# A change to a kernel

A Trainium2 kernel in raw Bass. Each change is traced through the code before it is run; then its result is given, and at the end why.

## The inputs

From the reference program:

~~~python
D_MODEL = 1024
BATCH = 1
SEQ = 256
DEPTH = 2
MEM_LEN = 256
EPS = 1e-6
Q_BLOCK = 128
A_HEADS = 8
A_QK_DIM = 64
A_V_DIM = 2 * A_QK_DIM
A_WIDTH = A_HEADS * A_V_DIM
B_WIDTH = D_MODEL // 2
CONV_W = 3
C_HEADS = 12
C_DIM = 128
C_WIDTH = C_HEADS * C_DIM
X_HEADS = 4
X_DIM = 128
X_WIDTH = X_HEADS * X_DIM
EVEN_MIX = A_WIDTH + B_WIDTH + X_WIDTH
ODD_MIX = C_WIDTH + X_WIDTH
EVEN_IN = 4 * A_WIDTH + 4 * B_WIDTH + 2 * X_WIDTH
ODD_IN = 4 * C_WIDTH + C_HEADS + 2 * X_WIDTH
DEPTH_2 = 1
GRID_W = 64
CTX_LEN = 256
HEAD_DIM = 64
ATTN_HEADS = 8
ATTN_KV_HEADS = 2
GQA_GROUP = ATTN_HEADS // ATTN_KV_HEADS
RET_HEADS = 8
ATTN_WIDTH = ATTN_HEADS * HEAD_DIM
KV_WIDTH = ATTN_KV_HEADS * HEAD_DIM
RET_WIDTH = RET_HEADS * HEAD_DIM
MIX_WIDTH = ATTN_WIDTH + RET_WIDTH
IN_PROJ_WIDTH = ATTN_WIDTH + 2 * KV_WIDTH + 4 * RET_WIDTH
FFN_HIDDEN = -(-8 * D_MODEL // (3 * 256)) * 256
N_MOD = 6
QBLOCK = 128
RET_CHUNK = 128
ROPE_BASE = 10000.0
ATTN_SCALE = HEAD_DIM ** -0.5
def setup_inputs(seed=0):
    out = dict(first_inputs(seed))
    for name, value in second_inputs(seed + 1).items():
        if name != "x":
            out[name + "_2"] = value
    return out
def setup_inputs(seed=0):
    import zlib
    import numpy as np
    out = dict(_drawn_inputs(seed))
    spreads = {}
    factors = {'e_norm_g': 3.112,
     'e_a_q_norm_g': 8.0,
     'e_a_k_norm_g': 8.0,
     'e_a_out_norm_g': 7.789,
     'e_b_conv_b': 8.0,
     'e_x_q_norm_g': 8.0,
     'e_x_k_norm_g': 8.0,
     'e_mem_norm_g': 8.0,
     'o_norm_g': 8.0,
     'o_c_q_norm_g': 8.0,
     'o_c_k_norm_g': 8.0,
     'o_x_q_norm_g': 8.0,
     'o_x_k_norm_g': 8.0,
     'o_mem_norm_g': 8.0,
     'g_post_mix_2': 200.0,
     'g_pre_ffn_2': 86.31,
     'g_post_ffn_2': 190.879,
     'q_norm_g_2': 64.0,
     'k_norm_g_2': 64.0,
     'ctx_2': 3.382,
     'c_ctx_2': 3.86,
     'b_mod_2': 8.0,
     'g_pre_mix_2': 8.0,
     'ret_decay_fwd_2': 8.0,
     'ret_decay_bwd_2': 8.0}
    for name, (base, spread) in spreads.items():
        noise = np.random.default_rng([zlib.crc32(name.encode()), seed]).standard_normal(out[name].shape)
        drawn = base * np.exp(spread * noise) if base else spread * noise
        out[name] = __import__('jax').numpy.asarray(drawn.astype(out[name].dtype))
    for name, factor in factors.items():
        out[name] = (out[name] * factor).astype(out[name].dtype)
    return out
~~~

## The kernel

This version passes the check below. Parts that the changes do not touch are left out, as marked.

~~~python
import math
from contextlib import ExitStack
import numpy as np
import concourse.bass as bass
from concourse import mybir
F32 = mybir.dt.float32
F32R = mybir.dt.float32r
ACT = mybir.ActivationFunctionType
ALU = mybir.AluOpType
AX = mybir.AxisListType
P = 128
D = 1024
T = 256
NT = T // P
KT = D // P
CW = 512
SUBK = 2
RAWK = 4
RAW_SLOTS, SPLIT_SLOTS, LEAD = 3, 4, 3
EPS = 1e-6
LAM_INIT = 0.8 - 0.6 * math.exp(-0.3 * 0)
FFN = 2816
EVEN_Y, ODD_Y, MIX_Y = 2048, 2048, 1024
BIG = -1e30
ROW = dict(e_norm=0, e_mem=8, o_norm=16, o_mem=24, pre_mix=32, pre_ffn=40, b_mod=48, c=96, c_ctx=104,
           conv_w=112, conv_b=124)
ROW2 = dict(aq=0, ak=1, aon=2, exq=3, exk=4, cq=5, ck=6, oxq=7, oxk=8)
CONST = {}
def constants():
# ... lines 30 to 39 left out
    at, out = 0, []
# ... lines 41 to 44 left out
    first = np.concatenate(out, axis=1)
# ... lines 46 to 55 left out
    return first, ret, np.ascontiguousarray(np.concatenate([cc, ss], axis=1))
class Step:
    def __init__(self, kind, panel=None, sub=None, h=None, src=None, dst=None, waits=(), xn=None, ready=None,
                 key=None, scale=None, bias=None, half=None, tile=None, gs=None, c=None, h_evac=None, gate=None,
# ... lines 60 to 66 stand in the diff
        self.tile, self.gs, self.c, self.h_evac, self.gate = tile, gs, c, h_evac, gate
        self.gate_tile, self.tiles, self.prev_s, self.part = gate_tile, tiles, prev_s, part
        self.what, self.after, self.rows, self.chunk, self.u, self.ctx = what, after, rows, chunk, u, ctx
        self.prev, self.mod_read, self.bias_done, self.which, self.mod_sb = prev, mod_read, bias_done, which, mod_sb
# ... lines 71 to 76 stand in the diff
class Sub:
    def __init__(self, i, panel, k0, nk, first, last, waits):
        self.i, self.panel, self.k0, self.nk, self.waits = i, panel, k0, nk, waits
        self.first, self.last = first, last
# ... lines 81 to 84 left out
    def __init__(self, type, g, j, tile, ready, gain=None, rows=None, part=0, base=0, kT_sb=None):
        self.type, self.g, self.j, self.tile, self.ready = type, g, j, tile, ready
# ... lines 87 to 90 left out
class Plan:
    def __init__(self):
        self.steps = []
        self.count = {}
        self.subs = []
        self.busy = {}
        self.acc_uses = 0
        self.src = {}
# ... lines 99 to 106 left out
    def tick(self, st, *names):
        for n in names:
            self.count[n] = self.count.get(n, 0) + 1
            st.on[n] = self.count[n]
    def step(self, kind, **kw):
        st = Step(kind, **kw)
        self.steps.append(st)
        return st
    def uses(self, st, bank, by):
        st.free[bank] = self.busy.get(bank)
        self.busy[bank] = (by, st.on[by])
    def next_acc(self, st, by):
        st.acc = self.acc_uses % 2
        st.free["acc"] = self.busy.get(("acc", st.acc))
        self.busy[("acc", st.acc)] = (by, st.on[by])
        self.acc_uses += 1
    def panel(self, w, col, ncols, src, evac, orient="tok", kts=KT, opened=False, order=None, put_off=False, **kw):
        pan = Panel(w, col, ncols, src, orient, kts)
        ev = Step("evac_" + evac, panel=pan, **kw)
# ... lines 126 to 132 stand in the diff
                 "mix": ("sq_ready", "sq_ready", "v_evac", "v_evac"), "ffa": ("tanh_ready", "gate_ready"), "ffb": ("ytmp_ready", "yhi_ready", "y_ready")}
        frees = {"norm": "qk_evac", "copy": "v_evac", "gate": "gate_ready", "conv_h": "v_evac", "conv_c": "conv_u",
                 "conv_b": "v_evac", "conv_z": "gate_ready", "resid": "resid_done", "forget": "forget_in",
                 "rope": "rope_done", "normrope": "norm_mid", "ctxkv": "v_evac", "latkv": "v_evac",
                 "mix": "v_evac", "ffa": "gate_ready", "ffb": "ytmp_ready"}
        pan.ev, pan.ticks, pan.frees = ev, ticks[evac], frees[evac]
        pan.acc = self.acc_uses % 2
        pan.free_acc = self.busy.get(("acc", pan.acc))
        self.acc_uses += 1
        pan.done = 0
        pan.put_off = put_off
        if not opened:
            for a, b in order or [(0, kts)]:
                self.parts(pan, a, b)
        return ev
    def parts(self, pan, first, end):
        for k0 in range(first, end, SUBK):
            nk = min(SUBK, end - k0)
            first = pan.done == 0
            pan.done += nk
            waits = []
# ... lines 154 to 160 stand in the diff
            self.subs.append(sub)
            self.steps.append(Step("sub", sub=sub))
            if sub.last:
                ev = pan.ev
                ev.done, ev.acc = len(self.subs), pan.acc
                self.tick(ev, *pan.ticks)
# ... lines 167 to 173 stand in the diff
                    self.put_off.append(ev)
                    if ev.kind == "evac_rope":
                        self.put_off.append(Step("late_half", first=ev))
# ... lines 177 to 188 left out
    def at(self, pos, make, rank=0):
        self.later.setdefault(max(pos, self.pos), []).append((rank, len(self.steps), make))
    def run_due(self, pos):
        for _, _, make in sorted(self.later.pop(pos, []), key=lambda x: x[0]):
            make()
# ... lines 194 to 212 stand in the diff
        self.heads += 1
        self.pending[h.g] = self.pending.get(h.g, 0) + 1
        kind = h.type
# ... lines 216 to 259 left out
        def due(at, make, rank=0):
# ... lines 261 to 327 left out
        for half in range(2):
            self.at(pos, lambda half=half: make(half))
    def residual(self):
        return [(n, self.count[n]) for n in ("resid_done", "post_done") if n in self.count]
    def load(self, what, after=0, rows=0):
        st = self.step("load", what=what, after=after, rows=rows)
        self.tick(st, "loaded_" + what)
        return st
    def mod(self, pos, chunk, ctx=False, gate=False):
# ... lines 337 to 343 left out
        def out():
# ... lines 345 to 348 left out
            st = self.step("mod_out", chunk=chunk, ctx=ctx, gate=gate, mod_read=self.count["mod_read"],
                           bias_done=self.count.get("bias_done", 0))
# ... lines 351 to 357 left out
def make_plan(stop=None):
    pl = Plan()
    def heads(kind, g, evs, base, n, tile0, gap=4, **kw):
        ready = [(s, e.on[s]) for e in evs for s in ("qk_evac", "v_evac") if s in e.on]
        for j in range(n):
            pl.head(Head(kind, g, j, tile0 + j, ready, **kw), base, gap)
# ... lines 364 to 378 stand in the diff
           pl.panel(W, 1536, CW, "x", "norm", gs=64, dst=("g1", 1)),
           pl.panel(W, 2560, CW, "x", "copy", dst=("g1", 2))]
# ... lines 381 to 385 left out
    evs = [pl.panel(W, 6144, CW, "x", "norm", gs=128, dst=("g0", 0)),
           pl.panel("e_w_mem_kv", 0, CW, "side", "norm", gs=128, dst=("g0", 1)),
           pl.panel("e_w_mem_kv", CW, CW, "side", "copy", dst=("g0", 2))]
# ... lines 389 to 395 stand in the diff
    pl.panel(W, 5120, CW, "x", "conv_b", "col")
    ev = pl.panel(W, 5632, CW, "x", "conv_z", "col", tile=8)
    st = pl.step("conv", gate=ev.on["gate_ready"], v_evac=pl.count["v_evac"])
# ... lines 399 to 414 stand in the diff
    pl.panel(W, 6144, 12, "x", "forget")
    pl.step("forget_log")
    def forget_sum():
        st = pl.step("forget_sum")
# ... lines 419 to 424 left out
    for g in range(3):
# ... lines 426 to 432 left out
        if g == 2:
            st = pl.norm_rows("g2", "g2", ("loaded_ctx", 16))
            pl.step("rope_tables")
# ... lines 436 to 443 stand in the diff
            pl.tick(s, "rows_in", "mask0", "mask1")
            masked["mask1"] = s.on["mask1"]
# ... lines 446 to 454 left out
    outs = [pl.panel("o_w_out", c * CW, CW, "y", "resid", kts=ODD_Y // P, c=c, opened=True) for c in range(2)]
# ... lines 456 to 458 left out
    if stop == 2:
        pl.flush()
# ... lines 461 to 470 stand in the diff
    v_evac = pl.count["v_evac"]
    def ctx_state():
        st = pl.step("ctx_state", v_evac=v_evac)
# ... lines 474 to 485 left out
        st = pl.step("gqa_kT", ready=[("rope_done", lat.on["rope_done"])])
# ... lines 487 to 498 left out
    outs = [pl.panel("w_out_2", c * CW, CW, "y", "mix", kts=MIX_Y // P, c=c, which=0, mod_sb=pl.count["mod_sb"],
# ... lines 500 to 505 left out
    ret_out()
    for o in outs:
# ... lines 508 to 522 stand in the diff
        slot = (j // CW) % 2
# ... lines 524 to 532 stand in the diff
def retention(pl, rq, pos):
    ready = [("rope_done", rq[1].on["rope_done"]), ("v_evac", rq[2].on["v_evac"])]
    turned, queries, scores, out = {}, {}, {}, {}
    def ret_q():
        st = pl.step("ret_q", rope_done=pl.count["rope_done"])
# ... lines 538 to 558 left out
        st = pl.step("ret_norm", half=half, ret_sb=pl.count["ret_sb"])
# ... lines 560 to 562 left out
        st = pl.step("ret_out", half=half, gate_ready=pl.gated[4])
# ... lines 564 to 580 left out
    for st in steps:
# ... lines 582 to 585 left out
        for n, kind, x in held:
# ... lines 587 to 602 left out
def finish(pl):
# ... lines 604 to 611 left out
    for st in pl.steps:
# ... lines 613 to 623 left out
    for st in out:
# ... lines 625 to 637 left out
            st.raw = mod_load
            st.raw.read = ("mod_read", st.on["mod_read"])
    pl.steps, pl.raws = out, raws
# ... lines 641 to 653 stand in the diff
    pl = make_plan(stop)
    ctx = ExitStack()
    with ctx:
# ... lines 657 to 666 left out
        xhi, xlo = (sb(n, [P, KT, T], F32R) for n in ("xhi", "xlo"))
        side_at = place[0]
        shi = sb("shi", [P, KT, T], F32R)
        slo_at = place[0]
        slo = sb("slo", [P, KT, T], F32R)
# ... lines 672 to 675 left out
        g2 = sb("g2", [P, 3072])
        zhi = sb("zhi", [P, 6, T], F32R, at=g2_at)
        zlo = sb("zlo", [P, 6, T], F32R, at=g2_at + 6 * T * 4)
        g0, g1 = sb("g0", [P, 3072]), sb("g1", [P, 3072])
        gates = sb("gates", [P, 16, T])
        h_res = sb("h_res", [P, NT, D])
# ... lines 682 to 685 left out
        scr = sb("scr", [P, 1024])
# ... lines 687 to 696 left out
        cols = sb("cols", [P, P + 9])
# ... lines 698 to 701 left out
        modc = sb("modc", [P, 2, 48])
        mcol = {n: sb("mc_" + n, [P, 8]) for n in ("mix_A", "ctx_A", "ffn_A")}
        small = sb("small", [P, 9, 16])
        half_neg = sb("half_neg", [P, 16])
        mixsq = sb("mixsq", [P, 2, NT])
# ... lines 707 to 724 left out
        rows_of = {"g0": g0[:, 0:2048].rearrange("p (t d) -> p t d", t=NT), "h": h_res[:, :, :],
                   "g2": g2[:, 0:2048].rearrange("p (t d) -> p t d", t=NT),
                   "gates": gflat[:, 0:2048].rearrange("p (t d) -> p t d", t=NT)}
# ... lines 728 to 744 left out
        acc = ctx.enter_context(nc.psum_tensor("acc", [P, 4, CW], F32))
# ... lines 746 to 748 left out
        S = {n: ctx.enter_context(nc.semaphore(n)) for n in SEMS}
        def acc2(a, n=CW):
            return acc[:, 2 * a:2 * a + 2, 0:n]
        def acct(a, n=4):
            return acc[:, 2 * a:2 * a + 2, :].rearrange("p b (c t) -> p (b c) t", t=T)[:, 0:n, :]
# ... lines 754 to 759 left out
        def y_part(k0, n, lo, p0=0, p1=P):
            t = ((yhi, zhi), (ylo, zlo))[lo][k0 >= 16]
            return t[p0:p1, k0 % 16:k0 % 16 + n, :]
        def scale_cols(key):
            if isinstance(key, int):
                return cols[:, key:key + 8]
            return {"mix_A": mcol["mix_A"][:, :], "ctx_A": mcol["ctx_A"][:, :], "ffn_A": mcol["ffn_A"][:, :],
                    "mix_B": modc[:, 0, 0:8], "ctx_B": modc[:, 1, 0:8], "ffn_B": modc[:, 0, 24:32]}[key]
# ... lines 768 to 773 left out
        def _(sp):
            for t in range(NT):
                sp.dma_start(rows_of["g0"][:, t, :], w["x"][0, t * P:(t + 1) * P, :]).then_inc(S[f"loaded_x{t}"], 16)
            for r in pl.raws:
# ... lines 778 to 780 left out
                src = w[r.w][r.row:r.row + r.nk * P, r.col:r.col + r.ncols].rearrange("(k p) n -> p k n", p=P)
# ... lines 782 to 791 left out
        def _(pe):
            mm, tr = nc.tensor.matmul, nc.tensor.transpose
            def wait(pair):
                if pair:
                    pe.wait_ge(S[pair[0]], pair[1])
            def sub(st):
                s, pan = st.sub, st.sub.panel
# ... lines 799 to 803 left out
                if pan.orient == "tok":
                    for t in range(NT):
                        o = acc[:, 2 * pan.acc + t, 0:pan.ncols]
                        for k in range(s.nk):
                            hi, lo = operand(pan.src, s.k0 + k)
                            a, z = s.first and k == 0, s.last and k == s.nk - 1
                            hi, lo = hi[:, t * P:(t + 1) * P], lo[:, t * P:(t + 1) * P]
# ... lines 811 to 813 left out
                else:
                    for c in range(pan.ncols // P):
                        o = acct(pan.acc)[:, c, :]
                        for k in range(s.nk):
                            hi, lo = operand(pan.src, s.k0 + k)
# ... lines 819 to 824 left out
            def setup(st):
                pe.wait_ge(S["loaded_rows"], 16 * 3)
                tr(tp[:, 0:P], rows1, ident)
# ... lines 828 to 838 stand in the diff
                h = st.h
                wait(st.free["tp"])
                for pair in h.ready:
                    wait(pair)
# ... lines 843 to 848 left out
            def scores(st):
                h = st.h
                pe.wait_ge(S["qkT_sb"], st.qkT_sb)
                for b in h.banks:
                    wait(st.free[b])
# ... lines 854 to 1033 left out
        def _(act):
# ... lines 1035 to 1043 left out
            def wait(pair):
                if pair and pair[1] > 0:
                    act.wait_ge(S[pair[0]], pair[1])
            def link(ins):
                chain[0] += 1
                ins.then_inc(S["act_chain"], 1)
                act.wait_ge(S["act_chain"], chain[0])
            def raises(ins, st, name):
                ins.then_inc(S[name], 1)
            def stat(st, i):
                return small[:, 3 * (st.on["rstd_ready"] % 3) + i, :]
            def before_squares(st):
                wait(("ms_ready", st.on["ms_ready"] - 1))
                wait(st.free["scr"])
            def squares(st, parts):
                for t, x in enumerate(parts):
                    ins = f(scr[:, 0:x.shape[1]], x, ACT.Square, accum_out=stat(st, 0)[:, t:t + 1])
                    if t + 1 < len(parts):
                        link(ins)
                ins.then_inc(S["sq_ready"], 1)
            def setup_gains(st):
                act.wait_ge(S["lam_in"], 1)
                f(small[:, 2, 14:16], small[:, 2, 12:14], ACT.Exp).then_inc(S["lam_exp"], 1)
                act.wait_ge(S["cols_sb"], 1)
                f(scol[:, :], cols[:, ROW["c"]:ROW["c"] + 16], ACT.Tanh, scale=0.5).then_inc(S["tanh_c"], 1)
                act.wait_ge(S["gains_ready"], 1)
            def split(st):
                s = st.sub
                raw_wait(act, s.raw)
                if s.i >= SPLIT_SLOTS:
                    act.wait_ge(S["sub_done"], s.i - SPLIT_SLOTS + 1)
                n = s.panel.ncols
# ... lines 1076 to 1102 stand in the diff
                f(scr[:, :].rearrange("p (t n) -> p t n", t=NT), acc2(st.acc), ACT.Square).then_inc(S["sq_ready"], 1)
            def evac_copy(st):
                act.wait_ge(S["sub_done"], st.done)
                if st.dst == ("g2", 2):
                    wait(("cum_out", 16))
                nc.scalar.copy(grp(*st.dst).rearrange("p (t n) -> p t n", t=NT), acc2(st.acc)).then_inc(S["v_evac"], 1)
            def evac_gate(st):
                act.wait_ge(S["sub_done"], st.done)
                n = st.panel.ncols // P
                f(gates[:, st.tile:st.tile + n, :], acct(st.acc, n), ACT.Tanh, scale=0.5).then_inc(S["tanh_ready"], 1)
            def evac_conv_h(st):
                act.wait_ge(S["sub_done"], st.done)
                nc.scalar.copy(g2[:, 0:1024].rearrange("p (c t) -> p c t", t=T), acct(st.acc)).then_inc(S["v_evac"], 1)
            def evac_conv_b(st):
                act.wait_ge(S["sub_done"], st.done)
# ... lines 1118 to 1239 left out
            def evac_mix(st):
                act.wait_ge(S["sub_done"], st.done)
                wait(st.free["scr"])
                f(scr[:, 0:CW], acc2(st.acc)[:, 0, :], ACT.Square, accum_out=mixsq[:, st.c, 0:1])\
                    .then_inc(S["sq_ready"], 1)
                wait(("v_evac", st.on["v_evac"] - 1))
                wait(("sq_ready", st.on["sq_ready"] - 1))
                f(scr[:, 0:CW], acc2(st.acc)[:, 1, :], ACT.Square, accum_out=mixsq[:, st.c, 1:2])\
                    .then_inc(S["sq_ready"], 1)
            def evac_ffb(st):
# ... lines 1250 to 1253 left out
            does = {"setup_gains": setup_gains, "split": split, "rows_norm": rows_norm, "rows_T": rows_T,
                    "evac_norm": evac_norm, "evac_normrope": evac_norm, "evac_copy": evac_copy, "evac_gate": evac_gate,
                    "evac_conv_z": evac_gate, "evac_ffa": evac_gate, "evac_conv_h": evac_conv_h,
                    "evac_conv_b": evac_conv_b, "conv": conv, "forget_log": forget_log, "forget_sum": forget_sum, "qkT": qkT_,
# ... lines 1258 to 1264 stand in the diff
        @block.vector
        def _(dve):
            tt, ts, stt = nc.vector.tensor_tensor, nc.vector.tensor_scalar, nc.vector.scalar_tensor_tensor
            chain = [0]
            def wait(pair):
                if pair and pair[1] > 0:
                    dve.wait_ge(S[pair[0]], pair[1])
            def link(ins):
                chain[0] += 1
                ins.then_inc(S["dve_chain"], 1)
                dve.wait_ge(S["dve_chain"], chain[0])
            def stat(st, i):
                return small[:, 3 * (st.on["rstd_ready"] % 3) + i, :]
# ... lines 1278 to 1280 left out
            def mean_rstd(st, n, size):
                mean(st, n, size)
                wait(("rstd_ready", st.on["rstd_ready"]))
# ... lines 1284 to 1287 left out
                nc.vector.tensor_copy(cols[:, :], tp[:, 0:P + 9]).then_inc(S["cols_sb"], 1)
            def setup_gains(st):
# ... lines 1290 to 1293 left out
                nc.vector.tensor_reduce(small[:, 2, 12:14], prod, AX.X, ALU.add).then_inc(S["lam_in"], 1)
# ... lines 1295 to 1301 left out
                dve.wait_ge(S["lam_exp"], 1)
                stt(neglam[:, :], small[:, 2, 15:16], -LAM_INIT, small[:, 2, 14:15], ALU.add, ALU.subtract)
                dve.wait_ge(S["tanh_c"], 1)
                link(stt(scol[:, :], scol[:, :], 1.0, cols[:, ROW["c"]:ROW["c"] + 16], ALU.add, ALU.mult))
                ts(scol[:, :], scol[:, :], 0.5, None, ALU.mult).then_inc(S["gains_ready"], 1)
                dve.wait_ge(S["gains_ready"], 1)
            def split(st):
                s, n = st.sub, st.sub.panel.ncols
                dve.wait_ge(S["hi_ready"], s.i + 1)
# ... lines 1311 to 1342 stand in the diff
                n, gs = 1024 // st.gs, st.gs
                wait(("sq_ready", st.on["sq_ready"]))
                link(nc.vector.tensor_reduce(stat(st, 0)[:, 0:n], heads_of(scr[:, :], n, gs), AX.X, ALU.add))
                mean(st, n, gs)
            def evac_norm_late(st):
                n, gs = 1024 // st.gs, st.gs
                wait(("rstd_ready", st.on["rstd_ready"]))
                tt(heads_of(grp(*st.dst), n, gs), acc2(st.acc).rearrange("p t (h d) -> p (t h) d", d=gs),
                   across(stat(st, 2)[:, 0:n], [P, n, gs]), ALU.mult).then_inc(S["qk_evac"], 1)
            def evac_gate(st):
                wait(("tanh_ready", st.on["tanh_ready"]))
                n = st.panel.ncols // P
                g = gates[:, st.tile:st.tile + n, :]
                stt(g, g, 1.0, acct(st.acc, n), ALU.add, ALU.mult).then_inc(S["gate_ready"], 1)
# ... lines 1357 to 1376 left out
            def conv(st):
                bb, y = (g2[:, a:a + 1024].rearrange("p (c t) -> p c t", t=T) for a in (1024, 2048))
                wait(("taps_done", 1))
                wait(("v_evac", st.v_evac))
                link(tt(y, y, bb, ALU.mult))
                wait(("gate_ready", st.gate))
                stt(y, y, 0.5, gates[:, 8:12, :], ALU.mult, ALU.mult).then_inc(S["ytmp_ready"], 1)
                wait(("yhi_ready", st.on["yhi_ready"]))
# ... lines 1385 to 1394 stand in the diff
                    .then_inc(S["forget_in"], 1)
            def forget_log(st):
                wait(("forget_in", 1))
                link(ts(fe[:, :, :], fx[:, :, :], -1.0, None, ALU.mult))
                tt(fe[:, :, :], fe[:, :, :], fx[:, :, :], ALU.min).then_inc(S["logf_a"], 1)
            def forget_sum(st):
                wait(("logf_e", 1))
                stt(logf[:, :, :], fx[:, :, :], 0.0, fe[:, :, :], ALU.min, ALU.subtract).then_inc(S["logf_ready"], 1)
# ... lines 1403 to 1496 left out
            def mod(st):
                raw_wait(dve, st.raw)
                half = RAWK // 2
                for k in range(st.part * half, st.part * half + half):
                    for v in range(2 if st.ctx else 1):
                        c = scol[:, 8 * v + RAWK * st.u + k:8 * v + RAWK * st.u + k + 1]
                        src = raw[:, st.raw.i % RAW_SLOTS, k, :]
                        if st.u == 0 and k == 0:
                            ins = ts(macc[:, v, :], src, c, None, ALU.mult)
                        else:
                            ins = stt(macc[:, v, :], src, c, macc[:, v, :], ALU.mult, ALU.add)
# ... lines 1508 to 1512 left out
            def mod_bias(st):
                wait(("bias_in", 16 * st.on["bias_in"]))
                tt(macc[0:1, 0, :], macc[0:1, 0, :], macc[0:1, 1, :], ALU.add).then_inc(S["bias_done"], 1)
            def mod_out(st):
                wait(("mod_ps", st.on["mod_ps"]))
                c = st.chunk
                if st.gate:
                    which = c >= 6
                    dve.wait_ge(S["loaded_post_ffn" if which else "loaded_post_mix"], 16)
                    g = post_gain[which][:, (c % 2) * CW:(c % 2 + 1) * CW]
                    tt(g, tp[:, :], g, ALU.mult).then_inc(S["mod_sb"], 1)
                    return
                for v in range(2 if st.ctx else 1):
                    last = tt(modc[:, v, 4 * c:4 * c + 4], opsum[:, 4 * v:4 * v + 4],
                              cols[:, ROW["b_mod"] + 4 * c:ROW["b_mod"] + 4 * c + 4], ALU.add)
                last.then_inc(S["mod_sb"], 1)
            def mod_cols(st):
# ... lines 1530 to 1537 stand in the diff
                for i, n in enumerate(("q", "k")):
                    g = growb[:, 64 * i:64 * i + 64]
                    def rep(a):
# ... lines 1541 to 1544 left out
            def evac_kv(st):
                ctx_side = st.kind == "evac_ctxkv"
                wait(("sq_ready", st.on["sq_ready"]))
                link(nc.vector.tensor_reduce(stat(st, 0)[:, 0:4], heads_of(scr[:, 0:256], 4, 64), AX.X, ALU.add))
                mean_rstd(st, 4, 64)
                tmp = scr[:, 256:512].rearrange("p (t h d) -> p t h d", t=NT, h=2)
# ... lines 1551 to 1554 left out
                dst = (ctx_k if ctx_side else lat_k).rearrange("p t (h d) -> p t h d", h=2)
# ... lines 1556 to 1647 left out
            def ret_norm(st):
# ... lines 1649 to 1659 left out
                tt(r, r, each(stat(st, 2)[:, 0:8]), ALU.mult).then_inc(S["rn_ready"], 1)
            def ret_out(st):
                wait(("rt_ps", st.on["rt_ps"]))
                z = scr[:, 0:512].rearrange("p (k t) -> p k t", t=T)
                wait(("gate_ready", st.gate_ready))
# ... lines 1665 to 1669 left out
            def evac_mix(st):
                dve.wait_ge(S["sub_done"], st.done)
                wait(("mod_sb", st.mod_sb))
                c = slice(st.c * CW, (st.c + 1) * CW)
                tt(mixed[:, 1, c], acc2(st.acc)[:, 1, :], post_gain[st.which][:, c], ALU.mult).then_inc(S["v_evac"], 1)
# ... lines 1675 to 1683 stand in the diff
                        ALU.mult, ALU.add).then_inc(S["post_done"], 1)
            def evac_ffb(st):
                dve.wait_ge(S["sub_done"], st.done)
                wait(st.free["scr"])
                n = len(st.tiles)
                z = scr[:, 0:n * T].rearrange("p (k t) -> p k t", t=T)
                wait(("gate_ready", st.gate))
# ... lines 1691 to 1712 left out
            def wait(pair):
                if pair and pair[1] > 0:
                    pool.wait_ge(S[pair[0]], pair[1])
# ... lines 1716 to 1801 left out
    named.update(const_first=first_c, const_ret=ret_c, const_rope=rope_c)
# ... lines 1803 to 1811 left out
~~~

## The check

Each version is built for the chip and then run in the instruction-level simulator with its race detector on. The run must end, and the outputs must be finite and agree with the reference within bounds. A version can fail by a data race, a semaphore race, a deadlock, NaN or inf, wrong values, a read of memory that it has not written, or a refusal by the build. The simulator fills memory that was never written with NaN and refuses most reads of bytes that still belong to an earlier tile.

## Change 1, to the kernel above

~~~diff
--- before.py
+++ after.py
@@ -60,7 +60,7 @@
                  gate_tile=None, tiles=None, prev_s=None, part=None, what=None, after=0, rows=0, chunk=None,
                  u=None, ctx=None, prev=None, mod_read=None, bias_done=None, which=None, mod_sb=None,
                  v_evac=None, g=None, rope_done=None, qfb=None, prev_o=None, qkT_sb=None, m_ready=None,
-                 am_ready=None, ret_sb=None, gate_ready=None, first=None, sq_ready=None):
+                 am_ready=None, ret_sb=None, gate_ready=None, first=None, sq_ready=None, both=False, summed=None, q=0):
         self.kind, self.on, self.free = kind, {}, {}
         self.panel, self.sub, self.h, self.src, self.dst, self.waits = panel, sub, h, src, dst, waits
         self.xn, self.ready, self.key, self.scale, self.bias, self.half = xn, ready, key, scale, bias, half
@@ -71,6 +71,7 @@
         self.v_evac, self.g, self.rope_done, self.qfb, self.prev_o = v_evac, g, rope_done, qfb, prev_o
         self.qkT_sb, self.m_ready, self.am_ready, self.ret_sb = qkT_sb, m_ready, am_ready, ret_sb
         self.gate_ready, self.first, self.sq_ready = gate_ready, first, sq_ready
+        self.both, self.summed, self.q = both, summed, q
 class Panel:
     def __init__(self, w, col, ncols, src, orient, kts):
         self.w, self.col, self.ncols, self.src, self.orient, self.kts = w, col, ncols, src, orient, kts
@@ -126,7 +127,7 @@
         ticks = {"norm": ("sq_ready", "ms_ready", "rstd_ready", "qk_evac"), "copy": ("v_evac",),
                  "gate": ("tanh_ready", "gate_ready"), "conv_h": ("v_evac",), "conv_c": ("conv_u",),
                  "conv_b": ("v_evac",), "conv_z": ("tanh_ready", "gate_ready"),
-                 "resid": ("resid_done",), "forget": ("forget_in",),
+                 "resid": ("resid_done", "resid_done", "sq_ready", "sq_ready"), "forget": ("forget_in",),
                  "rope": ("rope_done",), "normrope": ("sq_ready", "ms_ready", "rstd_ready", "norm_mid", "rope_done"),
                  "ctxkv": ("sq_ready", "ms_ready", "rstd_ready", "norm_mid", "v_evac", "rope_done"),
                  "latkv": ("sq_ready", "ms_ready", "rstd_ready", "norm_mid", "v_evac", "rope_done"),
@@ -154,7 +155,7 @@
             if first:
                 waits += [pan.free_acc] if pan.free_acc else []
             if pan.src in self.src:
-                waits.append(("rt_lo", self.src[pan.src] - (k0 < 4)))
+                waits.append(("rt_lo", self.src[pan.src] - 3 + k0 // 2))
             if pan.src == "y":
                 waits.append(("y_ready", max(self.tile_ready[k] for k in range(k0, k0 + nk))))
             sub = Sub(len(self.subs), pan, k0, nk, first, pan.done == pan.kts, waits)
@@ -167,7 +168,7 @@
                 self.busy[("acc", pan.acc)] = (pan.frees, ev.on[pan.frees])
                 scr_by = {"evac_norm": "ms_ready", "evac_rope": "rope_done", "evac_normrope": "rope_done",
                           "evac_ctxkv": "rope_done", "evac_latkv": "rope_done", "evac_ffb": "y_ready",
-                          "evac_mix": "sq_ready"}.get(ev.kind)
+                          "evac_mix": "sq_ready", "evac_resid": "sq_ready"}.get(ev.kind)
                 if scr_by:
                     self.uses(ev, "scr", scr_by)
                 if pan.put_off:
@@ -194,19 +195,31 @@
     def flush(self):
         while self.later:
             self.run_due(min(self.later))
-    def norm_rows(self, src, dst, *waits):
-        st = self.step("rows_norm", src=src, dst=dst, waits=waits)
-        self.tick(st, "sq_ready", "ms_ready", "rstd_ready", "rows_ready")
-        self.uses(st, "scr", "sq_ready")
+    def norm_rows(self, src, dst, *waits, both=False, summed=None):
+        st = self.step("rows_norm", src=src, dst=dst, waits=waits, both=both, summed=summed)
+        if summed is None:
+            self.tick(st, "sq_ready")
+        self.tick(st, "ms_ready", "rstd_ready", "rows_ready")
+        if both:
+            self.tick(st, "rows_ready", "rows_act", "rows_act")
+        if summed is None:
+            self.uses(st, "scr", "sq_ready")
         return st
-    def transposed(self, xn, ready, key, scale, bias=None):
-        for half in range(2):
-            st = self.step("rows_T", xn=xn, ready=ready, key=key, scale=scale, bias=bias, half=half)
+    def transposed(self, norm, key, scale, bias=None):
+        for q in range(4):
+            ready = [(n, norm.on[n] - 1 + q // 2 if norm.both else norm.on[n])
+                     for n in ("rows_ready", "rows_act") if n in norm.on]
+            st = self.step("rows_T", xn=norm.dst, ready=ready, key=key, scale=scale, bias=bias, q=q)
             self.tick(st, "rt_ps", "rt_hi", "rt_lo")
             if bias is not None:
-                self.tick(st, "rt_tmp")
                 self.uses(st, "scr", "rt_lo")
-            self.next_acc(st, "rt_tmp" if bias is not None else "rt_lo")
+                st.ready_cols = self.count["mcol_done"]
+            if q % 2 == 0:
+                self.next_acc(st, "rt_lo")
+                acc = st.acc
+            else:
+                st.acc, st.free["acc"] = acc, None
+                self.busy[("acc", acc)] = ("rt_lo", st.on["rt_lo"])
         self.src[key] = st.on["rt_lo"]
     def head(self, h, pos, gap=4):
         h.n = self.heads
@@ -364,15 +377,15 @@
             base += gap
         return base
     pl.step("setup")
-    st = pl.norm_rows("g0", "g0", ("loaded_x0", 16), ("loaded_x1", 16))
-    pl.transposed("g0", st.on["rows_ready"], "x", ROW["e_norm"])
+    st = pl.norm_rows("g0", "g0", ("loaded_x0", 16), ("loaded_x1", 16), both=True)
+    pl.transposed(st, "x", ROW["e_norm"])
     pl.step("setup_gains")
     W = "e_w_in"
     evs = [pl.panel(W, 0, CW, "x", "norm", gs=64, dst=("g0", 0))]
     stm = pl.norm_rows("h", "h", ("loaded_h", 16))
     evs += [pl.panel(W, 1024, CW, "x", "norm", gs=64, dst=("g0", 1)),
             pl.panel(W, 2048, CW, "x", "copy", dst=("g0", 2))]
-    pl.transposed("h", stm.on["rows_ready"], "side", ROW["e_mem"])
+    pl.transposed(stm, "side", ROW["e_mem"])
     b = heads("A", "g0", evs, pl.pos, 4, 0)
     pl.panel(W, 3072, CW, "x", "gate", "col", tile=0)
     evs = [pl.panel(W, 512, CW, "x", "norm", gs=64, dst=("g1", 0)),
@@ -389,7 +402,7 @@
     b = heads("X", "g0", evs, max(b, pl.pos), 4, 12, gain="ex")
     pl.panel(W, 6656, CW, "x", "gate", "col", tile=12)
     ch = pl.panel(W, 4096, CW, "x", "conv_h", "col")
-    pl.transposed("h", stm.on["rows_ready"], "side", ROW["o_mem"])
+    pl.transposed(stm, "side", ROW["o_mem"])
     pl.load("x", rows=pl.count["rt_ps"])
     pl.panel(W, 4608, CW, "x", "conv_c", "col", h_evac=ch.on["v_evac"])
     pl.step("conv_taps")
@@ -399,16 +412,16 @@
     pl.tick(st, "ytmp_ready", "yhi_ready", "y_ready")
     for k in range(8, 12):
         pl.tile_ready[k] = st.on["y_ready"]
-    for c in range(2):
-        pl.panel("e_w_out", c * CW, CW, "y", "resid", kts=EVEN_Y // P, c=c, order=[(0, 8), (12, 16), (8, 12)])
+    outs = [pl.panel("e_w_out", c * CW, CW, "y", "resid", kts=EVEN_Y // P, c=c, order=[(0, 8), (12, 16), (8, 12)])
+            for c in range(2)]
     assert not any(pl.pending.values())
     if stop == 1:
         pl.flush()
         pl.step("store")
         return finish(pl)
-    st = pl.norm_rows("h", "gates", *pl.residual())
+    st = pl.norm_rows("h", "gates", both=True, summed=outs)
     evs = [pl.panel("o_w_mem_kv", CW, CW, "side", "copy", dst=("g1", 2))]
-    pl.transposed("gates", st.on["rows_ready"], "x", ROW["o_norm"])
+    pl.transposed(st, "x", ROW["o_norm"])
     evs.append(pl.panel("o_w_mem_kv", 0, CW, "side", "norm", gs=128, dst=("g1", 1)))
     pl.tile_ready = {}
     W = "o_w_in"
@@ -436,8 +449,8 @@
         evs.append(pl.panel(W, 3072 + CW * g, CW, "x", "copy", dst=(buf, 2)))
         if g == 2:
             assert set(range(4)) <= set(pl.chunks)
-            pl.step("mod_cols", which="mix", mod_sb=pl.count["mod_sb"])
-            pl.transposed("g2", st.on["rows_ready"], "side", "ctx_A", "ctx_B")
+            pl.tick(pl.step("mod_cols", which="mix", mod_sb=pl.count["mod_sb"]), "mcol_done")
+            pl.transposed(st, "side", "ctx_A", "ctx_B")
         masked = {}
         def make_rows(g=g, masked=masked):
             s = pl.step("forget_rows", g=g, prev=pl.count.get("s_rd", 0))
@@ -461,10 +474,10 @@
         pl.step("store")
         return finish(pl)
     pl.load("ret", after=pl.count["o_ps"])
-    st = pl.norm_rows("h", "gates", *pl.residual())
+    st = pl.norm_rows("h", "gates", both=True, summed=[o.panel.ev for o in outs])
     pl.step("decays")
     pl.panel(V, 1280, CW, "side", "copy", dst=("g2", 0))
-    pl.transposed("gates", st.on["rows_ready"], "x", "mix_A", "mix_B")
+    pl.transposed(st, "x", "mix_A", "mix_B")
     pl.tile_ready = {}
     q = pl.panel(V, 0, CW, "x", "normrope")
     pl.panel(V, 1792, CW, "side", "copy", dst=("g2", 1))
@@ -508,15 +521,15 @@
         pl.parts(o.panel, 6, 8)
     assert set(pl.chunks) == set(range(10))
     pl.tile_ready = {}
-    st = pl.step("post", sq_ready=pl.count["sq_ready"], v_evac=pl.count["v_evac"])
+    st = pl.step("post", summed=outs, v_evac=pl.count["v_evac"])
     pl.tick(st, "ms_ready", "rstd_ready", "post_done", "post_done")
     if stop == 3:
         pl.step("store")
         return finish(pl)
     pl.load("post_ffn", after=pl.count["o_ps"])
-    st = pl.norm_rows("h", "gates", *pl.residual())
-    pl.step("mod_cols", which="ffn", mod_sb=pl.count["mod_sb"])
-    pl.transposed("gates", st.on["rows_ready"], "x", "ffn_A", "ffn_B")
+    st = pl.norm_rows("h", "gates", *pl.residual(), both=True)
+    pl.tick(pl.step("mod_cols", which="ffn", mod_sb=pl.count["mod_sb"]), "mcol_done")
+    pl.transposed(st, "x", "ffn_A", "ffn_B")
     pl.mod(pl.mod(pl.pos + 8, 10, gate=True), 11, gate=True)
     for j in range(0, FFN, CW):
         n = min(CW, FFN - j)
@@ -524,9 +537,10 @@
         a = pl.panel("w_ffn_in", j, n, "x", "ffa", "col", tile=4 * slot)
         pl.panel("w_ffn_in", FFN + j, n, "x", "ffb", "col", gate_tile=4 * slot, gate=a.on["gate_ready"],
                  tiles=list(range(j // P, (j + n) // P)))
+    outs = []
     for c in range(2):
-        pl.panel("w_ffn_out", c * CW, CW, "y", "mix", kts=FFN // P, c=c, which=1, mod_sb=pl.count["mod_sb"])
-    st = pl.step("post", sq_ready=pl.count["sq_ready"], v_evac=pl.count["v_evac"])
+        outs.append(pl.panel("w_ffn_out", c * CW, CW, "y", "mix", kts=FFN // P, c=c, which=1, mod_sb=pl.count["mod_sb"]))
+    st = pl.step("post", summed=outs, v_evac=pl.count["v_evac"])
     pl.tick(st, "ms_ready", "rstd_ready", "post_done", "post_done")
     pl.step("store")
     return finish(pl)
@@ -641,13 +655,13 @@
     return pl
 SEMS = """raw_loaded0 raw_loaded1 raw_loaded2 loaded_rows loaded_first loaded_x0 loaded_x1 loaded_h loaded_x loaded_ctx loaded_rope
 loaded_ret loaded_post_mix loaded_post_ffn hi_ready lo_ready sub_done mod_read mod_ps mod_sb
-sq_ready ms_ready rstd_ready rows_ready rt_ps rt_hi rt_lo rt_tmp qk_evac v_evac tanh_ready gate_ready
+sq_ready ms_ready rstd_ready rows_ready rows_act rt_ps rt_hi rt_lo qk_evac v_evac tanh_ready gate_ready
 conv_u resid_done forget_in rope_done norm_mid ytmp_ready yhi_ready y_ready
 qkT_ps qkT_sb s_ps s_rd mx_ready exp_ready p_ready PT_ps PT_sb o_ps on_ready oT_ps
 logf_ready logf_e cum_ps cum_sb cum_sb2 cum_out rows_in mask0 mask1
 gq_ps gq_sb gs_ps g_max g_exp g_p gPT_ps gPT_sb go_ps
 kfb_ready state_ps state_sb kT_ps kT_sb qfb_ready m_arg m_exp m_ready am_ready ret_sb ret_mid rn_ready
-post_done cols_ps cols_sb gains_ready lam_in lam_exp tanh_c lg_exp dec_arg dec_exp setup_pool bias_in bias_done logf_a
+post_done mcol_done cols_ps cols_sb gains_ready lam_in lam_exp tanh_c lg_exp dec_arg dec_exp setup_pool bias_in bias_done logf_a
 taps_done dve_chain act_chain pool_chain stored""".split()
 def program(nc, w, out, stop=None):
     first_c, ret_c, rope_c = constants()
@@ -828,11 +842,12 @@
                 mm(tp[:, P:P + 9], rows2, ident[0:9, 0:9], is_transpose=True).then_inc(S["cols_ps"], 1)
             def rows_T(st):
                 wait(st.free["acc"])
-                pe.wait_ge(S["rows_ready"], st.ready)
-                for k in range(4):
+                for pair in st.ready:
+                    wait(pair)
+                for k in range(2):
                     for t in range(NT):
-                        kk = 4 * st.half + k
-                        last = tr(acct(st.acc)[:, k, t * P:(t + 1) * P],
+                        kk = 2 * st.q + k
+                        last = tr(acct(st.acc)[:, kk % 4, t * P:(t + 1) * P],
                                   rows_of[st.xn][:, t, kk * P:(kk + 1) * P], ident)
                 last.then_inc(S["rt_ps"], 1)
             def qkT_(st):
@@ -1076,27 +1091,50 @@
                 nc.scalar.copy(whi[:, s.i % SPLIT_SLOTS, 0:s.nk, 0:n],
                                raw[:, s.raw.i % RAW_SLOTS, s.koff:s.koff + s.nk, 0:n]).then_inc(S["hi_ready"], 1)
             def rows_norm(st):
-                before_squares(st)
+                if st.summed is None:
+                    before_squares(st)
+                    for t in range(NT):
+                        for name, value in st.waits:
+                            if name != f"loaded_x{1 - t}":
+                                wait((name, value - (name == "post_done" and t == 0)))
+                        ins = f(scr[:, :], rows_of[st.src][:, t, :], ACT.Square, accum_out=stat(st, 0)[:, t:t + 1])
+                        if t == 0:
+                            link(ins)
+                    ins.then_inc(S["sq_ready"], 1)
+                if st.both:
+                    wait(("rstd_ready", st.on["rstd_ready"]))
+                    for c in (slice(0, CW), slice(CW, D)):
+                        f(rows_of[st.dst][:, 1, c], rows_of[st.src][:, 1, c], ACT.Copy, scale=stat(st, 2)[:, 1:2])\
+                            .then_inc(S["rows_act"], 1)
+            def rows_T(st):
+                hi = (xhi if st.key == "x" else shi)[:, 2 * st.q:2 * st.q + 2, :]
+                wait(("rt_ps", st.on["rt_ps"]))
+                a = scale_cols(st.scale)
+                if st.bias is None:
+                    for k in range(2):
+                        kk = 2 * st.q + k
+                        last = f(hi[:, k, :], acct(st.acc)[:, kk % 4, :], ACT.Copy, scale=a[:, kk:kk + 1])
+                    last.then_inc(S["rt_hi"], 1)
+                    return
+                wait(("mcol_done", st.ready_cols))
+                b = scale_cols(st.bias)
+                tmp = scr[:, st.q % 2 * CW:st.q % 2 * CW + CW].rearrange("p (k t) -> p k t", t=T)
+                for dst in (hi, tmp):
+                    if dst is tmp:
+                        wait(st.free["scr"] if st.q == 0 else ("rt_lo", st.on["rt_lo"] - 2))
+                    for k in range(2):
+                        kk = 2 * st.q + k
+                        last = f(dst[:, k, :], acct(st.acc)[:, kk % 4, :], ACT.Identity, scale=a[:, kk:kk + 1],
+                                 bias=b[:, kk:kk + 1])
+                last.then_inc(S["rt_hi"], 1)
+            def evac_resid(st):
+                wait(st.free["scr"])
                 for t in range(NT):
-                    for name, value in st.waits:
-                        if name != f"loaded_x{1 - t}":
-                            wait((name, value - (name == "post_done" and t == 0)))
-                    ins = f(scr[:, :], rows_of[st.src][:, t, :], ACT.Square, accum_out=stat(st, 0)[:, t:t + 1])
-                    if t == 0:
-                        link(ins)
-                ins.then_inc(S["sq_ready"], 1)
-            def rows_T(st):
-                hi = (xhi if st.key == "x" else shi)[:, 4 * st.half:4 * st.half + 4, :]
-                if st.bias is None:
-                    wait(("rt_ps", st.on["rt_ps"]))
-                    c = scale_cols(st.scale)
-                    for k in range(4):
-                        last = f(hi[:, k, :], acct(st.acc)[:, k, :], ACT.Copy,
-                                 scale=c[:, 4 * st.half + k:4 * st.half + k + 1])
-                else:
-                    wait(("rt_tmp", st.on["rt_tmp"]))
-                    last = nc.scalar.copy(hi, scr[:, :].rearrange("p (k t) -> p k t", t=T))
-                last.then_inc(S["rt_hi"], 1)
+                    wait(("resid_done", st.on["resid_done"] - 1 + t))
+                    if t == 1:
+                        wait(("sq_ready", st.on["sq_ready"] - 1))
+                    f(scr[:, 0:CW], h_res[:, t, st.c * CW:(st.c + 1) * CW], ACT.Square,
+                      accum_out=mixsq[:, st.c, t:t + 1]).then_inc(S["sq_ready"], 1)
             def evac_norm(st):
                 act.wait_ge(S["sub_done"], st.done)
                 before_squares(st)
@@ -1258,7 +1296,7 @@
                     "late_exp": late_exp, "g_q": g_q, "g_exps": g_exps, "g_PT": g_PT, "g_pv": g_pv, "PT": PT, "pv": pv, "oT": oT, "decays": decays, "ctx_state": ctx_state,
                     "evac_ctxkv": evac_kv, "evac_latkv": evac_kv, "gqa_kT": gqa_kT, "ret_T": ret_T,
                     "ret_T2": ret_T2, "ret_decay": ret_decay, "ret_pv": ret_pv, "ret_norm": ret_norm, "ret_out": ret_out,
-                    "evac_mix": evac_mix, "evac_ffb": evac_ffb}
+                    "evac_mix": evac_mix, "evac_resid": evac_resid, "evac_ffb": evac_ffb}
             for st in pl.steps:
                 if st.kind in does:
                     does[st.kind](st)
@@ -1311,32 +1349,39 @@
                 slot = s.i % SPLIT_SLOTS
                 tt(wlo[:, slot, 0:s.nk, 0:n], raw[:, s.raw.i % RAW_SLOTS, s.koff:s.koff + s.nk, 0:n],
                    whi[:, slot, 0:s.nk, 0:n].bitcast(F32), ALU.subtract).then_inc(S["lo_ready"], 1)
+            def panels_rstd(st, done):
+                wait(("sq_ready", done[0].on["sq_ready"]))
+                link(ts(stat(st, 0)[:, 0:NT], mixsq[:, 0, :], 1.0 / D, EPS, ALU.mult, ALU.add))
+                wait(("sq_ready", done[1].on["sq_ready"]))
+                stt(stat(st, 1)[:, 0:NT], mixsq[:, 1, :], 1.0 / D, stat(st, 0)[:, 0:NT], ALU.mult, ALU.add)\
+                    .then_inc(S["ms_ready"], 1)
+                wait(("rstd_ready", st.on["rstd_ready"]))
             def rows_norm(st):
-                wait(("sq_ready", st.on["sq_ready"]))
-                mean_rstd(st, NT, D)
+                if st.summed is None:
+                    wait(("sq_ready", st.on["sq_ready"]))
+                    mean_rstd(st, NT, D)
+                else:
+                    panels_rstd(st, st.summed)
+                dst, src = rows_of[st.dst], rows_of[st.src]
+                if st.both:
+                    for c in (slice(0, CW), slice(CW, D)):
+                        ts(dst[:, 0, c], src[:, 0, c], stat(st, 2)[:, 0:1], None, ALU.mult).then_inc(S["rows_ready"], 1)
+                    return
                 for t in range(NT):
-                    last = ts(rows_of[st.dst][:, t, :], rows_of[st.src][:, t, :], stat(st, 2)[:, t:t + 1], None,
-                              ALU.mult)
+                    last = ts(dst[:, t, :], src[:, t, :], stat(st, 2)[:, t:t + 1], None, ALU.mult)
                 last.then_inc(S["rows_ready"], 1)
             def rows_T(st):
-                k0 = 4 * st.half
-                hi, lo = (t[:, k0:k0 + 4, :] for t in ((xhi, xlo) if st.key == "x" else (shi, slo)))
+                k0 = 2 * st.q
+                hi, lo = (t[:, k0:k0 + 2, :] for t in ((xhi, xlo) if st.key == "x" else (shi, slo)))
                 a = scale_cols(st.scale)
                 if st.bias is None:
                     wait(("rt_hi", st.on["rt_hi"]))
-                    for k in range(4):
-                        last = stt(lo[:, k, :], acct(st.acc)[:, k, :], a[:, k0 + k:k0 + k + 1],
+                    for k in range(2):
+                        last = stt(lo[:, k, :], acct(st.acc)[:, (k0 + k) % 4, :], a[:, k0 + k:k0 + k + 1],
                                    hi[:, k, :].bitcast(F32), ALU.mult, ALU.subtract)
                     last.then_inc(S["rt_lo"], 1)
                     return
-                b = scale_cols(st.bias)
-                tmp = scr[:, :].rearrange("p (k t) -> p k t", t=T)
-                wait(("rt_ps", st.on["rt_ps"]))
-                wait(st.free["scr"])
-                for k in range(4):
-                    last = ts(tmp[:, k, :], acct(st.acc)[:, k, :], a[:, k0 + k:k0 + k + 1],
-                              b[:, k0 + k:k0 + k + 1], ALU.mult, ALU.add)
-                last.then_inc(S["rt_tmp"], 1)
+                tmp = scr[:, st.q % 2 * CW:st.q % 2 * CW + CW].rearrange("p (k t) -> p k t", t=T)
                 wait(("rt_hi", st.on["rt_hi"]))
                 tt(lo, tmp, hi.bitcast(F32), ALU.subtract).then_inc(S["rt_lo"], 1)
             def evac_norm(st):
@@ -1385,10 +1430,11 @@
                 tt(ylo[:, 8:12, :], y, yhi[:, 8:12, :].bitcast(F32), ALU.subtract).then_inc(S["y_ready"], 1)
             def evac_resid(st):
                 dve.wait_ge(S["sub_done"], st.done)
-                if st.on["resid_done"] == 1:
+                if st.on["resid_done"] == 2:
                     dve.wait_ge(S["loaded_x"], 16)
-                r = h_res[:, :, st.c * CW:(st.c + 1) * CW]
-                tt(r, acc2(st.acc), r, ALU.add).then_inc(S["resid_done"], 1)
+                for t in range(NT):
+                    r = h_res[:, t, st.c * CW:(st.c + 1) * CW]
+                    tt(r, acc2(st.acc)[:, t, :], r, ALU.add).then_inc(S["resid_done"], 1)
             def evac_forget(st):
                 dve.wait_ge(S["sub_done"], st.done)
                 tt(fx[:, :, :], acc2(st.acc, 12), fbb[:, :].unsqueeze(1).to_broadcast([P, NT, 12]), ALU.add)\
@@ -1530,8 +1576,10 @@
                 wait(("mod_sb", st.mod_sb))
                 for name, v, at, g in ((("mix_A", 0, 8, "pre_mix"), ("ctx_A", 1, 8, "pre_mix"))
                                        if st.which == "mix" else (("ffn_A", 0, 32, "pre_ffn"),)):
-                    link(stt(mcol[name][:, :], modc[:, v, at:at + 8], 1.0, cols[:, ROW[g]:ROW[g] + 8],
-                             ALU.add, ALU.mult))
+                    last = stt(mcol[name][:, :], modc[:, v, at:at + 8], 1.0, cols[:, ROW[g]:ROW[g] + 8],
+                               ALU.add, ALU.mult)
+                last.then_inc(S["mcol_done"], 1)
+                wait(("mcol_done", st.on["mcol_done"]))
             def rope_tables(st):
                 dve.wait_ge(S["loaded_rope"], 16 * 3)
                 base = ropes["ret"]
@@ -1675,9 +1723,7 @@
                 wait(("sq_ready", st.on["sq_ready"] - 1))
                 tt(mixed[:, 0, c], acc2(st.acc)[:, 0, :], post_gain[st.which][:, c], ALU.mult).then_inc(S["v_evac"], 1)
             def post(st):
-                wait(("sq_ready", st.sq_ready))
-                link(tt(stat(st, 0)[:, 0:NT], mixsq[:, 0, :], mixsq[:, 1, :], ALU.add))
-                mean_rstd(st, NT, D)
+                panels_rstd(st, [x.panel.ev for x in st.summed])
                 wait(("v_evac", st.v_evac))
                 for t in range(NT):
                     stt(h_res[:, t, :], mixed[:, t, :], stat(st, 2)[:, t:t + 1], h_res[:, t, :],
~~~

### Trace

1. Hunks in order.
 - `Step` gains `both`, `summed`, `q`.
 - `resid` ticks become `resid_done` x2 and `sq_ready` x2. The source wait becomes `self.src[pan.src] - 3 + k0 // 2`. `evac_resid` joins `scr_by` under `sq_ready`.
 - `norm_rows` takes `both` and `summed`; `rows_act` is new. `transposed` goes from 2 halves to 4 quarters, with `next_acc` on even q only. `rt_tmp` disappears and `mcol_done` appears.
 - Callers pass the norm step; `outs` are kept for the residual panels and `post`.
 - PE `rows_T` transposes two k per quarter. ACT `rows_norm`, `rows_T` and the new `evac_resid` change, and so do their DVE counterparts, `mod_cols` and `post`.

2. Source wait. Each `transposed` ticks `rt_lo` four times, so with final value L, quarter q signals L-3+q. A sub covers k0 and k0+1, with SUBK = 2 and k0 = 0, 2, 4, 6. The wait is L-3+k0//2, which gives L-3, L-2, L-1, L: exactly quarter k0/2. xhi needs `rt_hi`, but DVE's `rt_lo` follows its own wait on `rt_hi`, so hi is covered too. The counts agree.

3. Accumulators in `transposed`. At q=0, `next_acc(st, "rt_lo")` sets acc a and its prior user; q=1 reuses a with no free wait and records the later `rt_lo`. q=2 takes acc 1-a. acc a spans banks 2a and 2a+1. `acct` maps c = kk%4 to bank c//2: c 0,1 go to bank 2a and c 2,3 to bank 2a+1. So q=0 writes bank 2a while q=1 writes bank 2a+1. PE in q=1 can run while ACT and DVE read q=0, in different banks. PSUM collision is by bank and quadrant in the Trainium skill's PSUM page, so this is clean. PE in q=1 has free None, but PE already waited at q=0 for the whole acc. Within q=0, DVE waits `rt_hi`, which ACT raises on its last read, so ACT and DVE do not meet in the bank. ACT completes in strict FIFO, so the last increment covers both k.

4. The biased ACT path reads PSUM for both dst before `rt_hi`; DVE then reads only tmp and hi, and raises `rt_lo`. `last.then_inc` sits after the tmp loop. The next PE user waits `rt_lo`. Good. tmp halves: q%2*512. q=0 waits `st.free["scr"]`. q=1 waits `rt_lo` at on-2, meaning two quarters earlier: the value before `transposed` began plus 0. That is already true, yet the other half of scr was also freed by q=0's wait on the same queue. q=2 waits for q=0's `rt_lo`, and q=3 for q=1's. `uses(st,"scr","rt_lo")` for each quarter leaves q=3 as the last owner, so later users wait for all.

5. Does another `scr` writer come between? `uses` is taken in plan order and engines run `pl.steps`, apart from put-off steps. In `transposed` the four steps are appended back to back, so nothing is between them. The head tasks run by position, in sub steps, not here.

6. Biased path gain reads: mcol is written by DVE in `mod_cols`, and modc by DVE in `mod_out`. ACT waits `mcol_done` at `self.count["mcol_done"]`. All callers with bias: ctx (after the g==2 tick), mix (count 1) and ffn (count 2). Modc bias columns: `mod_cols` waits `mod_sb` before raising, so modc is ordered by DVE. In `mod_cols` the "mix" branch issues two stt, with only the last incrementing; DVE runs one after another and its completion follows FIFO order. The old code linked every one. Is the first stt's write visible when the second's semaphore fires? The vector queue is strict FIFO and the pipeline is drained between ops, so a later completion implies the earlier. The same idiom stands in `rows_T`, where `last.then_inc` covers several ops. `st.on["mcol_done"]` is set by `pl.tick(pl.step(...))`. Good. But is modc later overwritten while ACT reads? Chunks have their own columns `4*c`, each written once per vector; no.

7. Who reads the bias for "mix"? `modc[:, 0, 0:8]` is chunks 0,1; `ctx_B` is `modc[:, 1, 0:8]`; `ffn_B` is 24:32, chunks 6,7. The `mod_sb=pl.count["mod_sb"]` wait for ffn follows `set(pl.chunks) == set(range(10))`. Closed.

8. `norm_rows` ticks. With both: `rows_ready` ticks twice, as `tick` is called with it in the first call and again. `rows_act` twice. On DVE, two `ts` each raise `rows_ready`; on ACT two raise `rows_act`. `transposed`: on-1+q//2. q 0,1 wait for the first half, columns 0:512, kk 0..3; q 2,3 for the second. Row tile t=0 is DVE's and t=1 is ACT's. Exact. Without both: one `rows_ready`, both t; `rows_act` is absent from `norm.on`. Correct. When `stm` is transposed twice, the second waits the same value.

9. Who raises `rstd_ready`? The Pool code is left out, with a handler for `rows_norm` and presumably `post`; it raises after `ms_ready` from `stat(st,1)`. Mean's printed name goes with `mean(st, n, size)`, whose body is left out, so which stat slot Pool reads cannot be read. `panels_rstd` writes stat 1 and the result is read as stat 2; the three slots make stat 1 the likely mean. The deciding Pool lines are hidden, and `rows_norm` and `post` had been served there before.

10. `panels_rstd` arithmetic: stat0 = mixsq[0]/D + EPS, then mixsq[1]/D + stat0. The `link` orders the same-engine read. Does the hidden `mean` add EPS also, with Pool only a power? Consistent with that layout; hidden Pool code is not judged.

11. Stat slot reuse: slot = `rstd_ready` % 3, three columns groups of `small`. ACT reading `stat(st,2)[:,1:2]` in the both case occurs late on ACT. Reuse is three rstd steps later. DVE overwrites slot columns of a step three later in its `panels_rstd` or reduction. For ordinary steps, ACT's `before_squares` waits and ACT queue order puts ACT's read before its later squares, on which DVE waits. With `summed`, `wait(sq_ready)` for the panels may be early, but the ACT read concerned is of a step three rstd steps back; later rstd steps between have ACT squares after that read. Ordered. ACT's `link` and accum also: `stat(st,0)` is written by ACT after `ms_ready` of the previous; the three-slot spacing stands.
 `small[:, 2, 12:14]` lies outside: columns 0:12 belong to norms... `small` is [P, 9, 16] and rows norm uses columns 0:2. Clear.

12. Now `sq_ready` values, the delicate count. DVE `rows_norm` with summed waits `done[0].on["sq_ready"]`. `tick` for resid gives sq values n+1, n+2, so on is the second. ACT `evac_resid` raises two. Other ticks of `sq_ready` must be issued on ACT in tick order. The ticks take place in `parts` when `sub.last`, and the step is appended there unless put off. The residual panels are not put off, as `put_off` defaults False, so plan order equals ACT order. For the `o_w_out` panels, `opened=True` with parts later: `parts(o.panel, ...)` closes each, ticked at closing. Good. `outs` there holds `ev` from `panel`, so `o.panel.ev` is `ev`.
 `stat(st,...)` is not used by `evac_resid`; `before_squares` on other steps reads `ms_ready` only.

13. `evac_resid` on ACT: `wait(st.free["scr"])`, then t=0 waits `resid_done` at on-1, t=1 at on. on is the second tick. DVE raises one per t. h_res written by DVE at t, then read by ACT: ordered. At t=1 ACT waits `sq_ready` on-1, its own first square, so the scr rewrite is ordered. c=1: free["scr"] is ("sq_ready", c=0's on), which ACT waits. mixsq: written at [c, t], four distinct columns. Reuse by `evac_mix` later on ACT versus DVE's read: DVE `panels_rstd` for the o_w_out norm must precede `evac_mix` writing mixsq. ACT's second-residual `rows_norm` waits `rstd_ready` in `both`, which follows `ms_ready`, which follows both mixsq reads. `evac_mix` follows on ACT. Similarly for residual panel 1 to panel 2: the same wait. `post` for layer three has no ACT wait itself, but the ffn `rows_norm` waits `post_done` first on ACT. Good.

14. Does DVE `evac_resid` race with earlier readers of h_res? `resid_done == 2` for the first panel waits `loaded_x`; the two-tick value is right. `norm_rows("h","h")` and the load of x into h_res: `pl.load("x", rows=pl.count["rt_ps"])`, whose wait value counts `rt_ps` after side's last transposition, all four. The second panel pair adds to h while ACT is still reading h for the first norm? ACT `rows_norm` both reads `h_res[:,1]` and raises `rows_act`. The second pair's DVE add awaits PE's `sub_done` of y subs, which follow x subs, which follow `rt_lo`, which follow PE waits on `rows_act`. Transitively ordered.

15. `frees["resid"]` is `resid_done` with the second value: both t reads of PSUM done. DVE per-t reads of bank 2a+t; ACT reads only h_res. No collision. `residual()` waits for `resid_done` counts with `post_done`: the ffn `rows_norm` waits `resid_done` 4 and `post_done` minus one for t=0. DVE raises `resid_done` twice per panel, 4 in all. `store` handling of `resid_done` counts is in left-out lines; it uses counts or names not shown.

16. rows dst "gates" with both: ACT and DVE write `gates`. Earlier readers of gates: conv, y products, mostly DVE; the first writers wait on panel sums that follow all y uses. For ffn, readers of gates (ret gates) precede `y_ready`, then `post_done`. ACT's write comes after `rstd_ready`, so these are behind it. After transposition, `evac_gate` on ACT writes gates: it waits `sub_done` of x panels, which follow all four quarters. `g0` in place: DVE t=0, ACT t=1, each after ACT's own square read; t=0's square precedes `sq_ready`. Later `evac_norm_late` writes g0 after the panel's `sub_done`, behind `rt_lo`. Closed.

17. ACT `rows_norm` for x: waits are on both `loaded_x` by t. In DVE, writing `g0[:,0]` follows `sq_ready`; ordered. DVE's read of t=0 of h with `both` and `summed`: DVE itself wrote it, and the wait on `sq_ready` proves those writes landed. `h_res[:,1]` for c=1 on ACT: it waited `resid_done`. For ffn ACT waited `post_done`, and DVE reads its own after `sq_ready`.

18. Deadlock test in order: ACT at summed `rows_norm` waits `rstd_ready`, needing Pool, needing DVE, needing ACT's residual squares already issued. DVE at `rows_norm` waits `rstd_ready` on Pool. ACT's earlier steps, including splits, precede in plan. For the first panel, DVE's `lo_ready` splits are not blocked by ACT's later ones; finish() may move splits earlier, but its lines are left out. In biased `rows_T`, ACT waits `mcol_done`; DVE's `mod_cols` precedes and waits `mod_sb`, its own. For mix, it is long past. For ffn, `mod_cols` is planned after `rows_norm` on DVE, before `rows_T`. PE transposes need only rows and a free `acc`. No cycle.
 q=0's `free["scr"]` is waited between hi and tmp while the acc is held; the owner may be a head's step by an earlier plan position. No cycle shown.

19. Race detector on semaphore waits: `sq_ready`, raised only by ACT; `resid_done` and `mcol_done` only by DVE; `rows_act` only by ACT. `rows_ready` was DVE's. Single-engine increments in order. `ms_ready` is DVE's; its rise before `sq_ready`'s users is in tick order.
 `before_squares` waits `ms_ready` at on-1, which for a `post` or `summed` step is reached by DVE. `evac_mix` waits `v_evac`, unchanged.

20. Operand rules: ACT Copy with `[P,1]` scale exists in the old code; Identity with pointer scale and bias is an ACTIVATE with both, per the Trainium skill's ScalarE page. F32R output of `hi` from an activation is as before. tmp is fp32, hi the rounded value; both come from the same affine, so hi+lo holds. `ts` and `stt` have SBUF inputs at partition 0.

21. Weighing: counts, banks and slots close everywhere they are printed. The riskiest new access is ACT's `mixsq` square in `evac_resid` and its reuse, closed by `wait(("rstd_ready", st.on["rstd_ready"]))` on ACT. What remains is the left-out Pool, `store` and `finish` code. The forecast is a pass.

Verdict before the run: it passes the check (chance of passing: 75 in 100).

### Result

The version passed the check.

## Why change 1 passed

A near version failed with a data race:

~~~text
PsumBankConflict: PSUM bank conflict (core 0): DVE READ(acc) and the earlier Activation READ(acc) both use PSUM bank 0, partitions 0-31, and nothing orders them: the earlier instruction is Activation instruction #411 and engine DVE is only synchronized with Activation instructions through #409.
Prior Instruction I-7864 : ACT Activation out=[dt.float32r@shi_54_set+256:[[2048, 128], [1, 256]]] in=[dt.float32@acc_set+256:[[2048, 128], [1, 256]], dt.float32@modc_87_set+49:[[96, 128], [1, 1]], dt.float32@mc_ctx_A_89_set+1:[[8, 128], [1, 1]], 0] func=ActivationFunctionType.Identity  update:S[rt_hi]++1
[cut]
~~~

From that version to this one:

~~~diff
--- before.py
+++ after.py
@@ -1111,14 +1111,19 @@
                 wait(("rt_ps", st.on["rt_ps"]))
                 a = scale_cols(st.scale)
-                b = None
-                if st.bias is not None:
-                    wait(("mcol_done", st.ready_cols))
-                    b = scale_cols(st.bias)
-                for k in range(2):
-                    kk = 2 * st.q + k
-                    if b is None:
+                if st.bias is None:
+                    for k in range(2):
+                        kk = 2 * st.q + k
                         last = f(hi[:, k, :], acct(st.acc)[:, kk % 4, :], ACT.Copy, scale=a[:, kk:kk + 1])
-                    else:
-                        last = f(hi[:, k, :], acct(st.acc)[:, kk % 4, :], ACT.Identity, scale=a[:, kk:kk + 1],
+                    last.then_inc(S["rt_hi"], 1)
+                    return
+                wait(("mcol_done", st.ready_cols))
+                b = scale_cols(st.bias)
+                tmp = scr[:, st.q % 2 * CW:st.q % 2 * CW + CW].rearrange("p (k t) -> p k t", t=T)
+                for dst in (hi, tmp):
+                    if dst is tmp:
+                        wait(st.free["scr"] if st.q == 0 else ("rt_lo", st.on["rt_lo"] - 2))
+                    for k in range(2):
+                        kk = 2 * st.q + k
+                        last = f(dst[:, k, :], acct(st.acc)[:, kk % 4, :], ACT.Identity, scale=a[:, kk:kk + 1],
                                  bias=b[:, kk:kk + 1])
                 last.then_inc(S["rt_hi"], 1)
@@ -1377,12 +1382,5 @@
                     last.then_inc(S["rt_lo"], 1)
                     return
-                b = scale_cols(st.bias)
                 tmp = scr[:, st.q % 2 * CW:st.q % 2 * CW + CW].rearrange("p (k t) -> p k t", t=T)
-                wait(("rt_ps", st.on["rt_ps"]))
-                wait(st.free["scr"])
-                for k in range(2):
-                    last = ts(tmp[:, k, :], acct(st.acc)[:, (k0 + k) % 4, :], a[:, k0 + k:k0 + k + 1],
-                              b[:, k0 + k:k0 + k + 1], ALU.mult, ALU.add)
-                link(last)
                 wait(("rt_hi", st.on["rt_hi"]))
                 tt(lo, tmp, hi.bitcast(F32), ALU.subtract).then_inc(S["rt_lo"], 1)
~~~

The easiest place to break was a biased `rows_T` quarter, whose rounded part and full value both come from the same `acc` bank. Two k of 256 fp32 are 2 KiB, exactly one bank.

In the near version DVE waited only for `rt_ps` and `scr`, then read `acct(st.acc)` with `ts` before `wait(("rt_hi", st.on["rt_hi"]))`. ACT was reading the same columns for `hi`. I-7864 writes `shi` at +256 from `acc` at +256 with `modc` at +49, so it is k=1 of quarter 0 of the `ctx_A`/`ctx_B` transposition, in bank 0. The message does not name the DVE instruction; it is likely that quarter's `ts`. DVE was ordered only through Activation #409, not #411.

Here `for dst in (hi, tmp):` makes ACT do both PSUM reads, and `rt_hi` rises on the last. DVE waits for it and reads only `tmp` and `hi`, both SBUF. The unbiased path still reads `acc` on DVE, but after `rt_hi`.

The deciding rule stands in the message and in the Trainium skill's PSUM page: two engines on one bank and quadrant collide, read against read included. The chip was not run.

The trace in hindsight. The forecast was right. Step 4 decided it: ACT "reads PSUM for both dst before `rt_hi`; DVE then reads only tmp and hi".

Step 15, "4 in all", is false: four residual panels raise `resid_done` twice each, 8, and the ffn norm waits for 8. Step 11, "columns 0:12 belong to norms", is false: `gs=64` gives n = 16, columns 0:16. Step 6, "pipeline is drained between ops, so a later completion implies the earlier", draws on a drain that the Vector page calls "not a data-visibility fence". Step 12, "reads `ms_ready` only", is false: `before_squares` also has `wait(st.free["scr"])`.

Steps 9, 10, 15 and 18 leaned on left-out Pool, store and `finish` lines; the pass settles those doubts for the simulator only. Step 21 ranked `mixsq` above the bank shared by ACT and DVE.

To carry over. When a transposed PSUM result is evacuated as a rounded part and a remainder by two engines, check that the second engine's first read of that bank, reads included, waits for the first engine's last one, or takes its data from SBUF.
